# A change to a kernel

A Trainium2 kernel in raw Bass. Each change is traced through the code before it is run; then its result is given, and at the end why.

## The inputs

From the reference program:

~~~python
D_MODEL = 1024
BATCH = 1
SEQ = 1024
DEPTH = 2
DEC_BATCH = 8
DEC_SEQ = 16
PAST_LEN = 1024
CHUNK = 64
Q_BLOCK = 128
N_EVEN = (DEPTH + 1) // 2
N_ODD = DEPTH // 2
DN_ALPHA = (2.0 * DEPTH) ** 0.25
DN_BETA = (8.0 * DEPTH) ** -0.25
LN_EPS = 1e-5
NORM_EPS = 1e-6
ROPE_THETA = 500000.0
MLA_HEADS = 8
MLA_Q_LORA = 256
MLA_KV_LORA = 256
MLA_NOPE = 64
MLA_ROPE = 32
MLA_V = 64
MLA_SCALE = (MLA_NOPE + MLA_ROPE) ** -0.5
RET_HEADS = 8
RET_DK = 64
RET_DV = 64
RET_THETA = 10000.0
GLA_HEADS = 4
GLA_DK = 64
GLA_DV = 128
GLA_LOW_RANK = 16
GLA_GATE_NORM = 16.0
SWA_HEADS = 8
SWA_KV_HEADS = 2
SWA_GROUP = SWA_HEADS // SWA_KV_HEADS
SWA_HD = 64
WINDOW = 128
WINDOW_CHUNKS = WINDOW // CHUNK
SWA_ROT = SWA_HD // 4
SWA_SCALE = SWA_HD ** -0.5
D_FF = 2816
CONV_W = 3
EVEN_SIZES = (MLA_Q_LORA, MLA_KV_LORA, MLA_ROPE, RET_HEADS * RET_DK, RET_HEADS * RET_DK, RET_HEADS * RET_DV, RET_HEADS * RET_DV)
IN_EVEN = sum(EVEN_SIZES)
IN_ODD = sum(ODD_SIZES)
~~~

The reference program's inputs, by name, type and shape:

~~~text
x_prompt: float32 [1, 1024, 1024]
x_sample: float32 [8, 16, 1024]
cache_mla_ckv: float32 [1, 8, 1024, 256]
cache_mla_kpe: float32 [1, 8, 1024, 32]
state_ret: float32 [1, 8, 8, 64, 64]
state_gla: float32 [1, 8, 4, 64, 128]
cache_swa_k: float32 [1, 8, 128, 2, 64]
cache_swa_v: float32 [1, 8, 128, 2, 64]
state_ffn_conv: float32 [2, 8, 2, 5632]
w_in_even: float32 [1, 1024, 2592]
mla_q_norm: float32 [1, 256]
mla_w_uq: float32 [1, 256, 768]
mla_kv_norm: float32 [1, 256]
mla_w_ukv: float32 [1, 256, 1024]
ret_norm: float32 [1, 512]
w_out_even: float32 [1, 1024, 1024]
w_in_odd: float32 [1, 1024, 2320]
gla_w_a2: float32 [1, 16, 256]
gla_b_a: float32 [1, 256]
gla_norm: float32 [1, 512]
swa_sinks: float32 [1, 8]
w_out_odd: float32 [1, 1024, 1024]
ffn_w_up: float32 [2, 1024, 5632]
ffn_conv_w: float32 [2, 3, 5632]
ffn_conv_b: float32 [2, 5632]
ffn_w_down: float32 [2, 2816, 1024]
ln_mix_g: float32 [2, 1024]
ln_mix_b: float32 [2, 1024]
ln_ffn_g: float32 [2, 1024]
ln_ffn_b: float32 [2, 1024]
~~~

## The kernel

This version passes the check below. Parts that the changes do not touch are left out, as marked.

~~~python
from contextlib import contextmanager
import numpy as np
import concourse.bass as bass
from concourse import mybir
F = mybir.dt.float32
R = mybir.dt.float32r
ACT = mybir.ActivationFunctionType
ALU = mybir.AluOpType
AX = mybir.AxisListType
P = 128
D = 1024
KD = D // P
# ... lines 13 to 26 left out
FF = 2816
NJ = FF // P
# ... lines 29 to 60 left out
class Split:
    def __init__(self, c, name, n, width, src, ring=4, base=None):
# ... lines 63 to 71 left out
        self.w_hi = c.sem(name + "_hi_done")
# ... lines 73 to 77 left out
    def make_hi(self, act, i=0, ks=None):
        for k in ks or range(self.n):
            act.wait_ge(self.ld[k % self.ring], i * (self.n // self.ring) * 16 + (k // self.ring + 1) * 16)
            self.c.nc.scalar.activation(self.hi[:, k, :], self.raw[:, k % self.ring, :], ACT.Copy).then_inc(self.w_hi, 1)
# ... lines 82 to 84 left out
    def make_lo(self, eng, ops, half, i=0, ks=None):
        for k in ks or range(half, self.n, 2):
            eng.wait_ge(self.w_hi, i * self.n + k + 1)
            ops.tensor_tensor(self.lo[:, k, :], self.raw[:, k % self.ring, :],
                              self.hi[:, k, :].bitcast(F), ALU.subtract).then_inc(self.w_split[half], 1)
    def wait(self, pe, k, i=0):
# ... lines 91 to 103 left out
def phase_latents(c, M):
# ... lines 105 to 112 left out
    names = ("hi", "w_hi", "x_lo", "w_lo_pool", "w_lo_dve", "projected", "evacuated", "transposed", "latT_ready", "kpe_projected", "kpe_ready",
# ... lines 114 to 133 left out
    with nc.Block() as block:
        @block.sync
        def _(sp):
            arrive(lambda t: sp.dma_start(c.XM[:, t, :], A["xT"][t]).then_inc(xld[t], 16),
                   lambda k: sp.dma_start(raw(k), A["w_lat"][k]).then_inc(wld[k], 16))
            sp.dma_start(M.wk[:], A["w_uk"][0:2].rearrange("h p s n -> p s h n")).then_inc(M.wl, 16)
            sp.dma_start(M.wq[:], A["w_uq"][0:2].rearrange("h p s n -> p h s n")).then_inc(M.wl, 16)
# ... lines 141 to 152 left out
        def _(pool):
            for k in range(0, KD, 2):
                pool.wait_ge(wh, k + 1)
                nc.gpsimd.tensor_tensor(wlo[:, k, :], raw(k), whi[:, k, :].bitcast(F), ALU.subtract).then_inc(wlp, 1)
# ... lines 157 to 248 left out
        def _(dve):
            link = Chain(dve, dch)
            def lo_x(t):
                dve.wait_ge(xh, t + 1)
                ts = slice(t * P, (t + 1) * P)
                nc.vector.tensor_tensor(c.xTl[:, :, ts], rawx(t), c.xTh[:, :, ts].bitcast(F), ALU.subtract).then_inc(xlo, 1)
            def lo_w(k):
                if k % 2:
                    dve.wait_ge(wh, k + 1)
                    nc.vector.tensor_tensor(wlo[:, k, :], raw(k), whi[:, k, :].bitcast(F), ALU.subtract).then_inc(wlv, 1)
            def mean(n):
                h = ss[:, 2 * HALVES[n].start:2 * HALVES[n].stop]
                dve.wait_ge(ev, HALVES[n].stop)
                nc.vector.tensor_scalar(h, h, 1.0 / 256, NORM_EPS, ALU.mult, ALU.add).then_inc(rs_in, 1)
# ... lines 263 to 270 left out
            def kpe(g):
# ... lines 272 to 275 left out
                link(nc.vector.tensor_tensor(M.KT[64:96, xs], M.KT[64:96, xs], tmp[64:96, :], ALU.add))
# ... lines 277 to 288 left out
def phase_mla_prompt(c, M):
# ... lines 290 to 293 left out
    wq, wk, wl = M.wq, M.wk, M.wl
# ... lines 295 to 333 left out
    with nc.Block() as block:
        @block.sync
        def _(sp):
            def load(r):
                h = slice(2 * r, 2 * r + 2)
                sp.wait_ge(pa, index(r - 1, "q", 1, 2) + 1)
                sp.dma_start(wk[:], A["w_uk"][h].rearrange("h p s n -> p s h n")).then_inc(wl, 16)
                sp.dma_start(wq[:], A["w_uq"][h].rearrange("h p s n -> p h s n")).then_inc(wl, 16)
# ... lines 342 to 365 left out
        def _(pe):
            def piece(j):
# ... lines 368 to 372 left out
                else:
                    pe.wait_ge(wl, 32 * r + 32)
# ... lines 375 to 491 left out
        def _(dve):
            link = Chain(dve, dch)
            def piece(j):
# ... lines 495 to 502 left out
                link(nc.vector.tensor_tensor(q, q, tmp[64:96, :], ALU.add))
# ... lines 504 to 533 left out
def phase_mla_sample(c, M, W):
# ... lines 535 to 566 left out
    def ge(eng, sem, v):
        if not isinstance(v, int) or v > 0:
            eng.wait_ge(sem, v)
# ... lines 570 to 579 left out
    with nc.Block() as block:
        @block.gpsimd
        def _(pool):
            for started in (otr, otd):
                pool.sem_inc(started, 1)
            def kpe_lo(b, s):
                pool.wait_ge(khi, b + 1)
                nc.gpsimd.tensor_tensor(k3[s][32:64], kraw[s][32:64, 0:PAST], k3[s][32:64].bitcast(F), ALU.subtract).then_inc(ksp, 1)
# ... lines 588 to 624 left out
        def _(pe):
            def step(b, s, now, last1, last2):
                if now:
                    pe.wait_ge(qsp, b + 1)
                    ge(pe, ex, b)
# ... lines 630 to 714 left out
        def _(dve):
# ... lines 716 to 722 left out
            def queries_lo(b, s):
                dve.wait_ge(qhi, b + 1)
                nc.vector.tensor_tensor(ql[:, s], qb[:, s], qh[:, s].bitcast(F), ALU.subtract)
                nc.vector.tensor_tensor(q3[64:96, s], qpb[64:96, s, :], q3[64:96, s].bitcast(F), ALU.subtract).then_inc(qsp, 1)
            def keys_lo(b, s, which=range(4)):
                for n in which:
                    i = PIECES[n]
                    dve.wait_ge(chi, 4 * b + n + 1)
                    nc.vector.tensor_tensor(cacheL[s][i], cacheT[s][i], cacheH[s][i].bitcast(F), ALU.subtract).then_inc(csp, 1)
# ... lines 732 to 764 left out
class MixWeights:
# ... lines 766 to 772 left out
    def at(self, name, offset, shape, dt=F):
        assert offset % 32 == 0 and offset + 4 * int(np.prod(shape[1:])) <= self.size, name
        return self.c.nc.alloc_sbuf_tensor_at(name, shape, dt, offset=self.base + offset)
# ... lines 776 to 784 left out
    def make_lo(self, eng, ops, k, done):
        eng.wait_ge(self.mwd, k + 1)
        ops.tensor_tensor(self.w[:, k, 1], self.raw(k), self.w[:, k, 0].bitcast(F), ALU.subtract).then_inc(done, 1)
def phase_linear(c, block, ret, X, G):
# ... lines 789 to 818 left out
    S = c.sb(tag + "_state", [DK, 3, P])
# ... lines 820 to 836 left out
    if True:
# ... lines 838 to 1039 left out
        def _(dve):
            link = Chain(dve, dch)
            hs = lambda ap: ap.unsqueeze(1).broadcast_to([P, 4, ap.shape[-1]])
            def make_lo(i, ks):
                for k in ks:
                    dve.wait_ge(w.w_hi, i * KD + k + 1)
                    nc.vector.tensor_tensor(w.lo[:, k, :], w.raw[:, k % w.ring, :], w.hi[:, k, :].bitcast(F),
                                            ALU.subtract).then_inc(w.w_split[1], 1)
            def rotate(n):
                i, t = n // NT, n % NT
                dve.wait_ge(vgr, n + 1)
                if ret:
# ... lines 1052 to 1055 left out
                    link(nc.vector.tensor_tensor(ta[:], ta[:], tb[:], ALU.add))
# ... lines 1057 to 1064 left out
            def mask_and_state(n):
# ... lines 1066 to 1069 left out
                if t < TP:
# ... lines 1071 to 1076 left out
                    if ret:
                        link(nc.vector.tensor_tensor(tS[:], PS[:, 6, 0:P], S[:, n % 3, :], ALU.add))
                        link(nc.vector.scalar_tensor_tensor(S[:, (n + 1) % 3, :], tS[:], rG[:, i, 0:1], blk[:], ALU.mult, ALU.mult))
                    else:
                        link(nc.vector.tensor_scalar(tS[:], PS[0:DK, 6, 0:P], G.dec[:, d + 1:d + 2], None, ALU.mult))
                        link(nc.vector.scalar_tensor_tensor(S[:, (n + 1) % 3, :], S[:, n % 3, :], G.dec[:, d + 2:d + 3],
                                                            tS[:], ALU.mult, ALU.add))
                    dve.sem_inc(sr, 1)
                else:
# ... lines 1086 to 1089 left out
                    link(nc.vector.tensor_tensor(SN[:].rearrange("p b v -> p (b v)"), PS[0:DK, 6:8, :].rearrange("p b n -> p (b n)"),
                                                 S0[0:DK].rearrange("p b v -> p (b v)"), ALU.add))
# ... lines 1092 to 1107 left out
            def centre(i, tiles):
# ... lines 1109 to 1113 left out
                if ret:
                    link(nc.vector.tensor_reduce(out=heads(tiles), in_=o, axis=AX.X, op=ALU.add))
                    link(nc.vector.tensor_scalar(heads(tiles), heads(tiles), -1.0 / dv, None, ALU.mult))
                    link(nc.vector.tensor_tensor(o, o, stats_of(tiles), ALU.add))
            def spread(i, tiles):
# ... lines 1119 to 1121 left out
                link(nc.vector.tensor_reduce(out=heads(tiles), in_=big, axis=AX.X, op=ALU.add))
                nc.vector.tensor_scalar(heads(tiles), heads(tiles), 1.0 / dv, NORM_EPS, ALU.mult, ALU.add).then_inc(sti, 1)
# ... lines 1124 to 1169 left out
def phase_swa(c, G):
# ... lines 1171 to 1219 left out
    with nc.Block() as block:
# ... lines 1221 to 1545 left out
        def _(dve):
            link = Chain(dve, dch)
            hs = lambda ap: ap.unsqueeze(1).broadcast_to([P, 5, ap.shape[-1]])
            def make_lo(i, ks):
                for k in ks:
                    dve.wait_ge(w.w_hi, i * KD + k + 1)
                    nc.vector.tensor_tensor(w.lo[:, k, :], w.raw[:, k % w.ring, :], w.hi[:, k, :].bitcast(F),
                                            ALU.subtract).then_inc(w.w_split[1], 1)
            def rotate(n):
# ... lines 1555 to 1566 left out
                nc.vector.tensor_tensor(dst[:, :, 0:16], ta[:], tb[:], ALU.add).then_inc(qkr, 1)
            def halves_lo(n):
                i, t = where(n)
                dve.wait_ge(qkT, n + 1)
                for odd in range(2):
                    own = slice(64 * odd, 64 * odd + 64)
                    nc.vector.tensor_tensor(Q2[0:HD, slot(t), :, odd, :], PS[own, 2, 0:2 * P].rearrange("p (q n) -> p q n", q=2),
                                            Q1[own, slot(t), :, odd, :].bitcast(F), ALU.subtract)
                nc.vector.tensor_tensor(K1[HD:P, t, :], PS[0:64, 2, 2 * P:3 * P], K1[0:HD, t, :].bitcast(F), ALU.subtract).then_inc(qkl, 1)
            def take(m):
# ... lines 1577 to 1580 left out
                link(nc.vector.tensor_tensor(rs[:, m % 2, r], rs[:, m % 2, r], es[:, m % 2, r], ALU.add))
                link(nc.vector.reciprocal(ri[:, m % 2, r], rs[:, m % 2, r]))
            def attend(m):
# ... lines 1584 to 1594 left out
                nc.vector.tensor_tensor(es[:, m % 2, r], s, nm[:, m % 2, r], ALU.add).then_inc(nms, 1)
# ... lines 1596 to 1629 left out
            for s in range(SLOTS):
# ... lines 1631 to 1641 left out
                if s == 15:
                    dve.wait_ge(ln, 1)
                    dve.wait_ge(lgk, NT)
                    nc.vector.scalar_tensor_tensor(G.eN[:].rearrange("p t n -> p (t n)"), G.eN[:].rearrange("p t n -> p (t n)"), 0.0,
                                                   G.eB[:].rearrange("p t n -> p (t n)"), ALU.min, ALU.subtract).then_inc(gt, 1)
# ... lines 1647 to 1653 left out
            for k in range(1, KD, 2):
                dve.wait_ge(G.w.w_hi, k + 1)
                nc.vector.tensor_tensor(G.w.lo[:, k, :], G.w.raw[:, k % 4, :], G.w.hi[:, k, :].bitcast(F), ALU.subtract).then_inc(G.w.w_split[1], 1)
class Norm:
# ... lines 1658 to 1690 left out
    def centre(self, dve, link, t):
        x = self.c.XM[:, t, :]
        link(self.nc.vector.scalar_tensor_tensor(x, x, self.mv[:, t % 2, 0:1], self.gain, ALU.subtract, ALU.mult))
    def finish(self, dve, link, t, done):
# ... lines 1695 to 1697 left out
        self.nc.vector.scalar_tensor_tensor(x, x, mv, self.bias, ALU.mult, ALU.add).then_inc(done, 1)
# ... lines 1699 to 1701 left out
        self.nc.scalar.activation(x, x, ACT.Identity, bias=self.nb[:, t % 2:t % 2 + 1], scale=self.mv[:, t % 2, 1:2]).then_inc(self.nd, 1)
    def scale(self, pool, t):
        pool.wait_ge(self.nd, t + 1)
        x = self.c.XM[:, t, :]
        self.nc.gpsimd.tensor_tensor(x, x, self.gain, ALU.mult).then_inc(self.gd, 1)
    def add_bias(self, eng, ops, t, done=None):
        eng.wait_ge(self.gd, t + 1)
        x = self.c.XM[:, t, :]
        ops.tensor_tensor(x, x, self.bias, ALU.add).then_inc(done or self.xr, 1)
def phase_trunk(c, block, layer, m, L):
    nc, A, PS = c.nc, c.A, c.PS
    tag = f"tk{layer}_"
    more = layer == 0
    AS_IS = 4 if layer == 0 else 0
    xTh, xTl, XM = c.xTh, c.xTl, c.XM
    if nc.sbuf_base < m.base + m.size:
        c.sb(tag + "fence", [P, (m.base + m.size - nc.sbuf_base + 3) // 4])
    xin = m.at(tag + "xin", 0, [P, 2, D])
    mgb = m.at(tag + "mix_gb", 8192, [P, 2, D])
    cv = m.at(tag + "c", 0, [P, 2, UW])
    gf = m.at(tag + "g", 9376, [P, TOK])
    W7 = m.at(tag + "w7", 16384, [P, 7, 2, 512], R)
    t1 = m.at(tag + "t1", 32768, [P, 4, 576])
    u = m.at(tag + "u", 45056, [P, 2, UW])
    old = m.at(tag + "old", 54432, [P, 2, NJ * 16])
    new = m.at(tag + "new", 57248, [P, 2, NJ * 18])
    T4 = m.at(tag + "t4", 60416, [P, 2, 4, 576], R)
    s1 = m.at(tag + "s1", 78848, [P, 2, 320])
    wraw = m.at(tag + "wraw", 81920, [P, 2, D])
    Sw = m.at(tag + "sums", 90112, [P, 4, 512])
    mx8 = m.at(tag + "mixT_last", 90112, [P, 2, KD, P], R)
    cw = m.at(tag + "cw", 98304, [P, 2, NJ * 4])
# ... lines 1734 to 1740 stand in the diff
    gAB = ((m.at(tag + "g_even0", 60416, [P, 2, TOK], R), m.at(tag + "g_even1", 69632, [P, 2, TOK], R)),
           (m.at(tag + "g_odd0", 0, [P, 2, TOK], R), m.at(tag + "g_odd1", 49152, [P, 2, TOK], R)))
    graw = (m.at(tag + "graw0", 83456, [P, TOK]), m.at(tag + "graw1", 78848, [P, TOK]))
    draw = (m.at(tag + "draw0", 88064, [P, D]), m.at(tag + "draw1", 92160, [P, D]))
    rest = nc.alloc_sbuf_tensor_at(tag + "resid", [P, NT, D], F, offset=c.places["xT_hi"])
    fg = m.at(tag + "ffn_gain", 9216, [P, D])
    fb = m.at(tag + "ffn_bias", 88064, [P, D])
    mnorm = Norm(c, tag + "m_", mgb[:, 0, :], mgb[:, 1, :])
    fnorm = Norm(c, tag + "f_", fg[:], fb[:])
    resid = A["x_in"] if layer == 0 else A["x1"]
    dst = A["x1"] if layer == 0 else A["o_y"]
    flat = lambda a, b: PS[:, a:b, :].rearrange("p b n -> p (b n)")
    names = ("gb_loaded", "x_used", "mix_transposed", "mixT_hi", "mixT_ready", "last_half", "projected",
             "x_transposed", "xT_hi", "xT_ready", "dve")
    (gl_, xu, mt, mh, ml, lh, om, xt, xh, xlo, dch) = (c.sem(tag + s) for s in names)
    asis = c.sem(tag + "mix_as_is")
    xl = [c.sem(f"{tag}x_loaded{s}") for s in range(2)]
    xk = [c.sem(f"{tag}x_kept{t}") for t in range(NT)]
    mws = (m.mwp, m.mwv)
    names = ("consts", "a_loaded", "b_loaded", "up_hi", "up_split", "up_done", "u_taken",
             "xT_kept", "t_ready", "t_hi", "t_lo", "t_dve", "w_sums", "w_hi", "w_lo", "product", "act_taken", "dve_taken",
             "c0_ready", "conv_done", "halo_ready", "state_kept", "silu_done", "g_ready", "g_stored", "conv_link")
    (cl, la, lb, uh, us, um, ur, xf, tq, th, tl, tch, sd, wh, wl, pr, ea, ev,
     c0, cvd, hl, sk, si, gr, gst, cch) = (c.sem(tag + s) for s in names)
    names = ("d0_loaded", "d1_loaded", "g0_loaded", "g1_loaded", "dg_hi", "lo_pool", "lo_dve", "rest_loaded", "down_done", "added", "rest_added",
             "stored", "fdve", "fgb_loaded", "fx_transposed", "fxT_hi", "fxT_ready", "y_stored", "odd_normed")
    (d0l, d1l, g0l, g1l, dgh, dlp, dlv, rl, dm, ad, ra, outs, fch, fgl, fxt, fxh, fxlo, ys, fodd) = (c.sem(tag + s) for s in names)
    lab = (la, lb)
    LAST = NJ - 1
    STD = 1
    LOOP = NJ - STD - 2
    ORDER0 = ((1, 0), (1, 1), (0, 0), (0, 1), (1, 2), (1, 3), (0, 2), (0, 3))
# ... lines 1773 to 1783 left out
    def ge(eng, sem, v):
        if not isinstance(v, int) or v > 0:
            eng.wait_ge(sem, v)
# ... lines 1787 to 1825 left out
    T2x, T3x, T4x = ([x[:, hl_] for hl_ in range(2)] for x in (T2, T3, T4))
    A11, A12, S2, S3, A22, S1, S4 = range(7)
    PRODUCTS = ((A11, X11), (A12, X21), (S2, T2x), (S3, T3x), (A22, T4x), (S1, T1x), (S4, X22))
    FREED = (-8, -7, -6, -4, -2, -1, 0, None, None, 1, 2, 3, 4, 5)
    if True:
        @block.sync
        def _(sp):
            def raw(j, order=(0, 1)):
                for ab in order:
                    sp.dma_start(wraw[:, ab, :], pick(A["w_up"][layer, :, ab], j)).then_inc(lab[ab], 16)
# ... lines 1836 to 1841 left out
            def next_raw(w):
                sp.wait_ge(wl, 7 * (w - STD) + 5)
                sp.wait_ge(sd, 4 * (w - STD) + 4)
# ... lines 1845 to 1883 left out
            sp.wait_ge(wl, 7 * (LAST - STD + 1))
# ... lines 1885 to 1889 left out
            sp.wait_ge(ev, 14 * (LAST - STD) + 4)
# ... lines 1891 to 1896 left out
            sp.wait_ge(pr, 14 * (LAST - STD + 1))
# ... lines 1898 to 1912 left out
        def _(pool):
            for k in range(0, KD, 2):
                m.make_lo(pool, nc.gpsimd, k, m.mwp)
            def split_up(j, ab):
                pool.wait_ge(uh, 2 * j + 2 - ab)
                out = W7[:, 2 - 2 * ab:4 - 2 * ab]
                nc.gpsimd.tensor_tensor(out[:, :, 1], wraw[:, ab, :].rearrange("p (s n) -> p s n", s=2), out[:, :, 0].bitcast(F), ALU.subtract).then_inc(us, 1)
            def halos(j):
                for ab in (1, 0):
                    ge(pool, cvd, 2 * j - ab)
                    halo = u[:, ab, US:].rearrange("p (b t) -> p b t", b=NB)[:, :, 0:2]
                    nc.gpsimd.tensor_copy(halo, old[:, ab, cols(j, 16, 16)].rearrange("p (b t) -> p b t", b=NB)).then_inc(hl, 1)
            def keep_state(j, ab):
                if isinstance(j, int) and j < STD:
                    pool.wait_ge(ur, (6, 8)[1 - ab])
                else:
                    pool.wait_ge(ev, 14 * (j - STD) + 14 - 3 * ab)
                keep = new[:, ab, cols(j, 18, 18)]
                nc.gpsimd.tensor_copy(keep[:, 0:2], u[:, ab, SEQ:SEQ + 2])
                nc.gpsimd.tensor_copy(keep[:, 2:18].rearrange("p (b t) -> p b t", b=NB),
                                      u[:, ab, US:].rearrange("p (b t) -> p b t", b=NB)[:, :, ST:ST + 2]).then_inc(sk, 1)
            def w_lo(j, i):
                pool.wait_ge(wh, 7 * (j - STD) + i + 1)
                src = {A11: wraw[:, 0, 0:512], A12: wraw[:, 0, 512:D], A22: wraw[:, 1, 512:D]}.get(i)
                if src is None:
                    src = Sw[:, (S1, S2, S3, S4).index(i), :]
                nc.gpsimd.tensor_tensor(W7[:, i, 1], src, W7[:, i, 0].bitcast(F), ALU.subtract).then_inc(wl, 1)
            pool.wait_ge(gl_, 32)
            for t in range(NT - 1):
                mnorm.scale(pool, t)
            split_up(0, 1)
            split_up(0, 0)
            mnorm.scale(pool, NT - 1)
            pool.wait_ge(om, NT)
# ... lines 1947 to 1955 stand in the diff
                w_lo(1, i)
            for i in (A11, A12):
                w_lo(2, i)
            keep_state(1, 1)
            for i in (S2, S3, A22, S1, S4):
                w_lo(2, i)
            keep_state(1, 0)
            with pool.Fori(0, LOOP) as r:
                j = r + 2
                halos(j)
                for i in range(5):
                    w_lo(j + 1, i)
                keep_state(j, 1)
                for i in (5, 6):
                    w_lo(j + 1, i)
                keep_state(j, 0)
            def split_pair(p):
                pool.wait_ge(dgh, 4 * p + 1)
                nc.gpsimd.tensor_tensor(dAB[p % 2][:, 0, 1], draw[0][:], dAB[p % 2][:, 0, 0].bitcast(F), ALU.subtract).then_inc(dlp, 1)
                pool.wait_ge(dgh, 4 * p + 3)
                nc.gpsimd.tensor_tensor(gAB[p % 2][0][:, 1], graw[0][:], gAB[p % 2][0][:, 0].bitcast(F), ALU.subtract).then_inc(dlp, 1)
            halos(LAST)
            split_pair(0)
            keep_state(LAST, 1)
            keep_state(LAST, 0)
            for p in range(1, PAIRS):
                split_pair(p)
            pool.wait_ge(fgl, 32)
            for t in range(NT - len(WHOLE)):
                fnorm.scale(pool, t)
                if not by_dve(t):
                    fnorm.add_bias(pool, nc.gpsimd, t)
        @block.tensor
        def _(pe):
# ... lines 1990 to 1994 left out
                    last = nc.tensor.transpose(PS[:, k // 4, (k % 4) * P:(k % 4 + 1) * P], XM[:, t, k * P:(k + 1) * P], c.ident[:])
                last.then_inc(mt, 1)
            def x_t(t):
                pe.wait_ge(mnorm.xr, t + 1)
                if t == NT - 2:
                    pe.wait_ge(xu, NT - 1)
                elif t:
                    done = t - 1 if t == NT - 1 else t
                    pe.wait_ge(xlo, done)
                    pe.wait_ge(xf, done)
                for k in range(KD):
                    last = nc.tensor.transpose(PS[:, x_banks(t) + k // 4, (k % 4) * P:(k % 4 + 1) * P], XM[:, t, k * P:(k + 1) * P], c.ident[:])
                last.then_inc(xt, 1)
            def mix_part(t, half, k):
                if t == 0:
                    pe.wait_ge(mws[k % 2], k // 2 + 1)
                return mm3(nc, PS[:, 2 + 2 * (t % 2) + half, :], (mixT(0, k, t), mixT(1, k, t)), (m.w[:, k, 0, half, :], m.w[:, k, 1, half, :]),
                           k == 0, k == KD - 1)
            def mix(t, half):
                for k in range(KD):
                    last = mix_part(t, half, k)
                return last
            def up_part(ab, g, bank):
                n, at = WIDTH[g // 2], 576 * (g % 2) + AT[g // 2]
                for k in range(KD):
                    s, ks = 2 - 2 * ab + k // 4, slice(k % 4 * P, k % 4 * P + P)
                    last = mm3(nc, PS[:, bank, 0:n], (W7[:, s, 0, ks], W7[:, s, 1, ks]), (xTh[:, k, at:at + n], xTl[:, k, at:at + n]),
                               k == 0, k == KD - 1)
                last.then_inc(um, 1)
            def products(j, first=False):
                jj = j - STD
# ... lines 2026 to 2032 stand in the diff
                            pe.wait_ge(ea, 2 * jj + q - 6)
                        elif q < 7 and first:
                            pe.wait_ge(ur, (3, 4, 7, 8, 8, 8, 8)[q])
                            if q == 4:
                                pe.wait_ge(xf, NT)
                        else:
                            pe.wait_ge(ev, 14 * jj + FREED[q])
                        n, at = WIDTH[p], AT[p]
                        for k in range(4):
                            ks = slice(k * P, k * P + P)
                            last = mm3(nc, PS[:, q % 7, 0:n], (W7[:, s, 0, ks], W7[:, s, 1, ks]), (x[0][:, k, at:at + n], x[1][:, k, at:at + n]),
                                       k == 0, k == 3)
                        last.then_inc(pr, 1)
            def half_down(out, q, i, t, half, first, last):
                cs = slice(half * 512, half * 512 + 512)
                return mm3(nc, out, (gAB[q][i][:, 0, tile(t)], gAB[q][i][:, 1, tile(t)]), (dAB[q][:, i, 0, cs], dAB[q][:, i, 1, cs]), first, last)
            def have_pair(p):
                pe.wait_ge(dlp, 2 * p + 2)
                pe.wait_ge(dlv, 2 * p + 2)
            def down(p, q):
                have_pair(p)
                for n in range(HALVES):
                    ge(pe, ad, HALVES * p + n - 5)
                    if isinstance(p, int) and p == 0 and n < 6:
                        pe.wait_ge(ev, 14 * (LAST - STD + 1) + FREED[n])
                    for i in range(2):
                        last = half_down(PS[:, n % 6, :], q, i, n // 2, n % 2, i == 0, i == 1)
                    last.then_inc(dm, 1)
            def f_t(t):
                pe.wait_ge(*normed(t))
                if t == 4:
# ... lines 2064 to 2138 left out
        def _(act):
# ... lines 2140 to 2158 left out
            def hi_up(j, ab, done):
                act.wait_ge(lab[ab], 16 * j + 16)
                ge(act, um, done)
                nc.scalar.activation(W7[:, 2 - 2 * ab:4 - 2 * ab, 0], wraw[:, ab, :].rearrange("p (s n) -> p s n", s=2), ACT.Copy).then_inc(uh, 1)
            def take(j, p):
# ... lines 2164 to 2166 left out
                if j:
                    act.wait_ge(cvd, 2 * j - ab)
                    act.wait_ge(sk, 2 * j - ab)
                to_u(ab, g // 2, g % 2, lambda out, view: nc.scalar.activation(out, view(PS[:, bank, :]), ACT.Copy)).then_inc(ur, 1)
            def w_hi(j, i):
                jj = j - STD
                src = {A11: wraw[:, 0, 0:512], A12: wraw[:, 0, 512:D], A22: wraw[:, 1, 512:D]}.get(i)
                if src is None:
                    n = (S1, S2, S3, S4).index(i)
                    act.wait_ge(sd, 4 * jj + n + 1)
                    src = Sw[:, n, :]
                elif i == A11:
                    act.wait_ge(la, 16 * j + 16)
                elif i == A22:
                    act.wait_ge(lb, 16 * j + 16)
                if isinstance(j, int) and j == STD:
                    act.wait_ge(um, 6 if i in (A11, A12) else 8)
                    if i >= 4:
                        act.wait_ge(tl, 4)
                else:
                    act.wait_ge(pr, 14 * jj - 14 + 2 * i + 2)
                nc.scalar.activation(W7[:, i, 0], src, ACT.Copy).then_inc(wh, 1)
            def centre_tap(j, ab):
                if isinstance(j, int) and j < STD:
                    act.wait_ge(ur, (6, 8)[1 - ab])
                else:
                    act.wait_ge(ev, 14 * (j - STD) + 14 - 3 * ab)
                act.wait_ge(hl, 2 * j + 2 - ab)
                ge(act, gr, j)
                nc.scalar.activation(cv[:, ab, 2:], u[:, ab, 2:], ACT.Identity, bias=cw[:, ab, col4(j, 3)], scale=cw[:, ab, col4(j, 2)]).then_inc(c0, 1)
            def silu(j):
                act.wait_ge(cvd, 2 * j + 2)
                nc.scalar.activation(cv[:, 0, 2:], cv[:, 0, 2:], ACT.Silu).then_inc(si, 1)
            def keep_s1(j, p):
                act.wait_ge(pr, 14 * (j - STD) + p + 1)
                if not isinstance(j, int) or j > STD:
                    act.wait_ge(ev, 14 * (j - STD) - 11 + p)
                nc.scalar.activation(s1[:, p, 0:WIDTH[p]], PS[:, p, 0:WIDTH[p]], ACT.Copy).then_inc(ea, 1)
            def t3_hi():
# ... lines 2206 to 2215 stand in the diff
                act.wait_ge(((d0l, d1l), (g0l, g1l))[g][i], 16 * p + 16)
                if isinstance(p, int) and p == 0:
                    act.wait_ge(pr, 14 * (LAST - STD) + (10 if g else 8))
                elif isinstance(p, int) and p == 1:
                    act.wait_ge(gr, NJ)
                    act.wait_ge(sk, 2 * NJ)
                    if n == 3:
                        act.wait_ge(outs, 16)
                else:
                    act.wait_ge(dm, HALVES * p - HALVES)
                return i, g
            def dg_pair(p, q, ns=range(4)):
                for n in ns:
                    i, g = dg_hi(p, n)
                    if g:
                        nc.scalar.activation(gAB[q][i][:, 0], graw[i][:], ACT.Copy).then_inc(dgh, 1)
                    else:
                        nc.scalar.activation(dAB[q][:, i, 0], draw[i][:], ACT.Copy).then_inc(dgh, 1)
            mix_hi(0)
            act.wait_ge(L.pv, NT * 4)
            act.wait_ge(L.s1r, 4)
            m.make_hi(act, 3)
            m.make_hi(act, 4)
            L.finish_stats()
            m.make_hi(act, 5)
            act.wait_ge(L.td, L.norms)
            m.make_hi(act, 6)
            m.make_hi(act, 7)
            for t in range(NT):
                if t + 1 < NT:
                    mix_hi(t + 1)
                if t >= 3:
                    x_hi(t - 3)
                    x_keep(t - 3)
                if t == NT - 1:
                    act.wait_ge(lh, 1)
                    hi_up(0, 1, 0)
                    hi_up(0, 0, 0)
                mnorm.root(act, t)
                mnorm.normalise(act, t)
            x_hi(NT - 3)
            x_keep(NT - 3)
            for p in range(8):
                take(0, p)
                if p in (0, 2):
# ... lines 2261 to 2276 stand in the diff
            act.wait_ge(um, 8)
            nc.scalar.activation(T1x[0], t1[:], ACT.Copy).then_inc(th, 1)
            silu(0)
            for i in (A22, S1, S4):
                w_hi(1, i)
            w_hi(2, A11)
            w_hi(2, A12)
            centre_tap(1, 1)
            for i in (S2, S3, A22, S1, S4):
                w_hi(2, i)
            centre_tap(1, 0)
            def window(j):
                keep_s1(j, 0)
                keep_s1(j, 1)
                silu(j - 1)
            with act.Fori(0, LOOP) as r:
                j = r + 2
                window(j)
                for i in range(5):
                    w_hi(j + 1, i)
                centre_tap(j, 1)
                for i in (5, 6):
                    w_hi(j + 1, i)
                centre_tap(j, 0)
            window(LAST)
            dg_pair(0, 0)
            centre_tap(LAST, 1)
            centre_tap(LAST, 0)
            silu(LAST)
            dg_pair(1, 1)
            with act.Fori(0, (PAIRS - 3) // 2) as r:
# ... lines 2308 to 2324 left out
        def _(dve):
# ... lines 2326 to 2328 left out
            def mix_lo(t):
# ... lines 2330 to 2333 left out
                if AS_IS:
                    nc.vector.tensor_tensor(mixT(1, slice(0, AS_IS), t), by_k(XM[:, t, 0:AS_IS * P]),
                                            mixT(0, slice(0, AS_IS), t).bitcast(F), ALU.subtract)
                if t == 0:
                    dve.wait_ge(mh, 1)
                nc.vector.tensor_tensor(mixT(1, slice(AS_IS, KD), t), by_k(flat(AS_IS // 4, 2)),
                                        mixT(0, slice(AS_IS, KD), t).bitcast(F), ALU.subtract).then_inc(ml, 1)
            def x_lo(t):
                dve.wait_ge(xh, t + 1)
                b = x_banks(t)
                nc.vector.tensor_tensor(placed(xTl, slice(0, KD), t), from_k(flat(b, b + 2), t), placed(xTh, slice(0, KD), t).bitcast(F), ALU.subtract).then_inc(xlo, 1)
            mix_lo(0)
            m.make_lo(dve, nc.vector, 1, m.mwv)
            L.norm_late(0)
            m.make_lo(dve, nc.vector, 3, m.mwv)
            L.norm_late(1)
            m.make_lo(dve, nc.vector, 5, m.mwv)
            m.make_lo(dve, nc.vector, 7, m.mwv)
            for t in range(NT):
                if t + 1 < NT:
                    mix_lo(t + 1)
                if t >= 3:
                    x_lo(t - 3)
                if t >= 1:
                    mnorm.add_bias(dve, nc.vector, t - 1)
                dve.wait_ge(om, t + 1)
                dve.wait_ge(xl[t % 2], 16 * (t // 2 + 1))
                link(nc.vector.scalar_tensor_tensor(XM[:, t, :], xin[:, t % 2, :], ALPHA, flat(2 + 2 * (t % 2), 4 + 2 * (t % 2)), ALU.mult, ALU.add))
                dve.sem_inc(xu, 1)
                mnorm.stats(dve, link, t)
                mnorm.rstd(dve, link, t)
            x_lo(NT - 3)
            x_lo(NT - 2)
            mnorm.add_bias(dve, nc.vector, NT - 1)
            x_lo(NT - 1)
            tlink = Chain(dve, tch)
            f32 = lambda ap: ap.bitcast(F)
            def sums(out, a, b, ks=slice(0, 4)):
                at = slice(0, ks.stop - ks.start)
# ... lines 2373 to 2383 stand in the diff
            sums(t3, x22, x12)
            dve.sem_inc(tq, 1)
            for part, ks in zip(t2, SUMMED):
                sums(part, x22, of_sum(t1), ks)
            dve.sem_inc(tq, 1)
            for part, ks in zip(t2, SUMMED):
                sums(t4[:, ks], x21, of_sum(part, ks.start), ks)
            dve.sem_inc(tq, 1)
            def conv(j, ab, tap):
                i = 2 * j + 2 - ab
                if tap:
                    dve.wait_ge(c0, i)
                    nc.vector.scalar_tensor_tensor(cv[:, ab, 2:], u[:, ab, 1:UW - 1], cw[:, ab, col4(j, 1)], cv[:, ab, 2:], ALU.mult, ALU.add).then_inc(cch, 1)
                else:
                    dve.wait_ge(cch, i)
                    nc.vector.scalar_tensor_tensor(cv[:, ab, 2:], u[:, ab, 0:UW - 2], cw[:, ab, col4(j, 0)], cv[:, ab, 2:], ALU.mult, ALU.add).then_inc(cvd, 1)
            def gate(j):
                dve.wait_ge(si, j + 1)
                dve.wait_ge(cvd, 2 * j + 2)
                ge(dve, gst, 16 * j)
                nc.vector.tensor_tensor(gf[:, 0:SEQ], cv[:, 0, 2:US], cv[:, 1, 2:US], ALU.mult)
                new_a, new_b = (cv[:, ab, US:].rearrange("p (b t) -> p b t", b=NB)[:, :, 2:] for ab in range(2))
                nc.vector.tensor_tensor(gf[:, SEQ:].rearrange("p (b t) -> p b t", b=NB), new_a, new_b, ALU.mult).then_inc(gr, 1)
            def t_lo(n, x, full):
# ... lines 2408 to 2427 stand in the diff
                jj = j - STD
                dve.wait_ge(pr, 14 * jj + 3 + p)
                dve.wait_ge(ea, 2 * jj + 1 + p)
                dve.wait_ge(sk, 2 * j)
                to_u(0, p, 0, lambda out, view: plus(1, p, out, view, view(s1[:, p, :]))).then_inc(ev, 1)
            def take_u2(j, p):
                dve.wait_ge(pr, 14 * (j - STD) + 5 + p)
                to_u(0, p, 1, lambda out, view: plus(2, p, out, view, view(s1[:, p, :]))).then_inc(ev, 1)
            def take_u3(j, p):
                jj = j - STD
                dve.wait_ge(pr, 14 * jj + 7 + p)
                dve.wait_ge(ev, 14 * jj + 3 + p)
                last = plus(3, p, prompt_u(1, p, 1), as_prompt, prompt_u(0, p, 1))
                if p:
                    last = plus(3, p, sample_u(1, 1), as_sample, sample_u(0, 1))
                last.then_inc(ev, 1)
            def take_21(j, p):
                jj = j - STD
                dve.wait_ge(pr, 14 * jj + 9 + p)
                dve.wait_ge(ev, 14 * jj + 5 + p)
                last = plus(4, p, prompt_u(1, p, 0), as_prompt, prompt_u(1, p, 1))
                if p:
                    last = plus(4, p, sample_u(1, 0), as_sample, sample_u(1, 1))
                last.then_inc(ev, 1)
            def take_22(j, p):
                dve.wait_ge(pr, 14 * (j - STD) + 11 + p)
                to_u(1, p, 1, lambda out, view: plus(5, p, out, view, out)).then_inc(ev, 1)
            def take_u4(j, p):
                to_u(0, p, 1, lambda out, view: plus(5, p, out, view, out)).then_inc(ev, 1)
            def take_12(j, p):
                jj = j - STD
                dve.wait_ge(pr, 14 * jj + 13 + p)
                dve.wait_ge(ev, 14 * jj + 10 + 2 * p)
                to_u(0, p, 1, lambda out, view: plus(6, p, out, view, out)).then_inc(ev, 1)
            def window(j, nxt=True):
                take_11(j, 0)
                take_11(j, 1)
                take_u2(j, 0)
                take_u2(j, 1)
                if nxt:
                    w_sum(j + 1, 0)
                take_u3(j, 0)
                if nxt:
                    w_sum(j + 1, 1)
                take_u3(j, 1)
                if nxt:
                    w_sum(j + 1, 2)
                take_21(j, 0)
                if nxt:
                    w_sum(j + 1, 3)
                take_21(j, 1)
            def take_p5(j):
                for p in range(2):
                    take_22(j, p)
                    take_u4(j, p)
            def window_end(j):
                take_12(j, 0)
                conv(j, 1, 1)
                take_12(j, 1)
                conv(j, 1, 0)
# ... lines 2488 to 2504 stand in the diff
            gate(0)
            take_u3(1, 0)
            take_u3(1, 1)
            take_21(1, 0)
            take_21(1, 1)
            take_p5(1)
            for n in range(4):
                w_sum(2, n)
            window_end(1)
            with dve.Fori(0, LOOP) as r:
                window(r + 2)
                take_p5(r + 2)
                window_end(r + 2)
            def d_lo(p, q):
                dve.wait_ge(dgh, 4 * p + 2)
                nc.vector.tensor_tensor(dAB[q][:, 1, 1], draw[1][:], f32(dAB[q][:, 1, 0]), ALU.subtract).then_inc(dlv, 1)
            def g_lo(p, q):
                dve.wait_ge(dgh, 4 * p + 4)
                nc.vector.tensor_tensor(gAB[q][1][:, 1], graw[1][:], f32(gAB[q][1][:, 0]), ALU.subtract).then_inc(dlv, 1)
            def add(p, n, first=False):
                dve.wait_ge(dm, HALVES * p + n + 1)
                x = XM[:, n // 2, n % 2 * 512:n % 2 * 512 + 512]
                if first:
                    nc.vector.tensor_copy(x, PS[:, n % 6, :]).then_inc(ad, 1)
                else:
                    nc.vector.tensor_tensor(x, x, PS[:, n % 6, :], ALU.add).then_inc(ad, 1)
            def add_rest(p, t):
                dve.wait_ge(ad, HALVES * p + 2 * t + 2)
                nc.vector.scalar_tensor_tensor(XM[:, t, :], rest[:, t, :], ALPHA, XM[:, t, :], ALU.mult, ALU.add).then_inc(ra, 1)
            def pair(p, q):
                for n in range(HALVES):
                    add(p, n, isinstance(p, int) and p == 0)
# ... lines 2537 to 2549 left out
            conv(LAST, 1, 1)
            take_12(LAST, 1)
            conv(LAST, 1, 0)
            conv(LAST, 0, 1)
            conv(LAST, 0, 0)
# ... lines 2555 to 2564 left out
            def tail_add(t):
                dve.wait_ge(dm, ADDED + t + 1)
                b = 2 * tail_pair(t)
                nc.vector.tensor_tensor(XM[:, t, :], XM[:, t, :], flat(b, b + 2), ALU.add).then_inc(ad, 1)
            def f_lo(t):
                dve.wait_ge(fxh, t + 1)
                nc.vector.tensor_tensor(xTl[:, :, tile(t)], by_k(flat(f_banks(t), f_banks(t) + 2)), f32(xTh[:, :, tile(t)]), ALU.subtract).then_inc(fxlo, 1)
# ... lines 2572 to 2593 left out
def build(nc, A, mask_columns, stages=99):
    c = Ctx(nc, A)
    c.at = mask_columns
# ... lines 2597 to 2609 left out
    with nc.cleanup_on_exit():
        M = Bag()
# ... lines 2612 to 2617 left out
        M.wl = c.sem("mla_w_loaded")
# ... lines 2619 to 2668 left out
        parts, at = [], 0
# ... lines 2670 to 2776 left out
def returned(o):
    y = o["o_y"].reshape(TOK, D)
    kpe = o["o_kpe"].T
    conv = o["o_conv"].reshape(2, P, 2, NJ, 18)
    conv = conv.transpose(0, 4, 2, 3, 1).reshape(2, 18, 2 * FF)
# ... lines 2782 to 2789 left out
    return (c(y[:SEQ].reshape(1, SEQ, D)), c(y[SEQ:].reshape(NB, ST, D)), o["o_ckv_p"].reshape(1, 1, SEQ, 256),
            c(kpe[:SEQ]).reshape(1, 1, SEQ, ROPE), o["o_ret_p"][None, None], o["o_gla_p"][None, None], c(kp), c(vp),
            c(conv[:, :2]).reshape(2, 1, 2, 2 * FF), o["o_ckv_s"].reshape(1, NB, ST, 256), c(kpe[SEQ:]).reshape(1, NB, ST, ROPE),
            o["o_ret_s"][None], o["o_gla_s"][None], c(ks), c(vs), c(conv[:, 2:]).reshape(2, NB, 2, 2 * FF))
# ... lines 2794 to 2808 left out
~~~

## The check

Each version is built for the chip and then run in the instruction-level simulator with its race detector on. The run must end, and the outputs must be finite and agree with the reference within bounds. A version can fail by a data race, a semaphore race, a deadlock, NaN or inf, wrong values, a read of memory that it has not written, or a refusal by the build. The simulator fills memory that was never written with NaN and refuses most reads of bytes that still belong to an earlier tile. The race detector takes semaphore waits and drains, with what follows from them, as order. Queue order serves between TensorE's matmuls and transposes, except in the row-tile case below; on another engine it does not order a compute instruction's write after an earlier compute instruction's read, whatever the distance. It also counts as data races, when nothing orders them, two engines on one PSUM bank and 32-partition quadrant, reads included; two matmuls from different row tiles of one tiling mode into one bank and quadrant; and two Pool instructions in which different Q7 cores both read or both write the same 16 partitions, the cores being counted from each operand's start partition. A wait on an engine's compute instruction covers its earlier compute instructions. Most reads of SBUF or PSUM bytes last written under another tensor's name are refused, padding included.

## Change 1, to the kernel above

~~~diff
--- before.py
+++ after.py
@@ -1734,7 +1734,7 @@
     over = c.places["x_or_mix"]
     T2 = nc.alloc_sbuf_tensor_at(tag + "t2", [P, 2, 4, 576], R, offset=over)
     T3 = nc.alloc_sbuf_tensor_at(tag + "t3", [P, 2, 4, 576], R, offset=over + 18432)
-    t2 = (m.at(tag + "t2_front", 90112, [P, 3, 576]), m.at(tag + "t2_end", 78848, [P, 1, 576]))
+    t2 = (m.at(tag + "t2_front", 9376, [P, 3, 576]), m.at(tag + "t2_end", 78848, [P, 1, 576]))
     t3 = m.at(tag + "t3_sum", 60416, [P, 4, 576])
     t4 = m.at(tag + "t4_sum", 69632, [P, 4, 576])
     dAB = (m.at(tag + "d_even", 16384, [P, 2, 2, D], R), m.at(tag + "d_odd", 32768, [P, 2, 2, D], R))
@@ -1947,9 +1947,11 @@
             nc.gpsimd.memset(u[:, :, 0:2], 0.0)
             pool.wait_ge(cl, 32)
             halos(0)
+            for i in (A11, A12):
+                w_lo(1, i)
             keep_state(0, 1)
             keep_state(0, 0)
-            for i in (A11, A12, S2, S3):
+            for i in (S2, S3):
                 w_lo(1, i)
             halos(1)
             for i in (A22, S1, S4):
@@ -2026,7 +2028,7 @@
                 for i, (s, x) in enumerate(PRODUCTS):
                     pe.wait_ge(wl, 7 * jj + s + 1)
                     if first and 2 <= i <= 5:
-                        pe.wait_ge(tl, max(i - 1, 2))
+                        pe.wait_ge(tl, i - 1)
                     for p in range(2):
                         q = 2 * i + p
                         if q in (7, 8):
@@ -2206,10 +2208,11 @@
                 act.wait_ge(tq, 4)
                 nc.scalar.activation(T3x[0], t3[:], ACT.Copy).then_inc(th, 1)
             def t2_hi():
+                act.wait_ge(tq, 4)
                 nc.scalar.activation(T2x[0][:, 0:3], t2[0][:], ACT.Copy)
                 nc.scalar.activation(T2x[0][:, 3:4], t2[1][:], ACT.Copy).then_inc(th, 1)
             def t4_hi():
-                act.wait_ge(tl, 1)
+                act.wait_ge(tl, 2)
                 nc.scalar.activation(T4x[0], t4[:], ACT.Copy).then_inc(th, 1)
             def dg_hi(p, n):
                 i, g = n % 2, n // 2
@@ -2261,16 +2264,17 @@
                     x_hi(NT - 2 + p // 2)
                 if p in (1, 3):
                     x_keep(NT - 2 + p // 2)
+                if p == 5:
+                    w_hi(1, A11)
+                    w_hi(1, A12)
+            w_hi(1, S2)
+            w_hi(1, S3)
             act.wait_ge(cl, 32)
             centre_tap(0, 1)
             centre_tap(0, 0)
-            w_hi(1, A11)
-            w_hi(1, A12)
+            t2_hi()
             t3_hi()
-            t2_hi()
-            w_hi(1, S2)
-            w_hi(1, S3)
-            act.wait_ge(tl, 2)
+            act.wait_ge(tl, 1)
             keep_s1(1, 0)
             keep_s1(1, 1)
             t4_hi()
@@ -2373,11 +2377,24 @@
                 main = nc.vector.tensor_tensor(in_tiles(out[:, at]), a(0, ks), b(0, ks), ALU.subtract)
                 tlink(main)
                 tlink(nc.vector.tensor_tensor(out[:, at, 512:576], a(1, ks), b(1, ks), ALU.subtract))
+            def w_sum(j, n):
+                jj = j - STD
+                a11, a12, a21, a22 = (wraw[:, ab, h * 512:h * 512 + 512] for ab in range(2) for h in range(2))
+                if n == 0:
+                    dve.wait_ge(la, 16 * j + 16)
+                    dve.wait_ge(lb, 16 * j + 16)
+                    ge(dve, wl, 7 * jj)
+                if n in (1, 3):
+                    dve.wait_ge(sd, 4 * jj + n)
+                x, y, op = ((a21, a22, ALU.add), (Sw[:, 0, :], a11, ALU.subtract), (a11, a21, ALU.subtract), (a12, Sw[:, 1, :], ALU.subtract))[n]
+                nc.vector.tensor_tensor(Sw[:, n, :], x, y, op).then_inc(sd, 1)
             def of_x(g, kh):
                 return lambda end, ks: (ends if end else whole)(g, kh, ks)
             def of_sum(ap, first=0):
                 return lambda end, ks: ap[:, ks.start - first:ks.stop - first, 512:576] if end else in_tiles(ap[:, ks.start - first:ks.stop - first])
             x11, x12, x21, x22 = (of_x(g, kh) for kh, g in ((0, 0), (0, 1), (1, 0), (1, 1)))
+            for n in range(4):
+                w_sum(1, n)
             dve.wait_ge(xf, NT)
             sums(t1, x12, x11)
             dve.sem_inc(tq, 1)
@@ -2408,20 +2425,9 @@
                 dve.wait_ge(th, n + 1)
                 nc.vector.tensor_tensor(x[1], full, f32(x[0]), ALU.subtract).then_inc(tl, 1)
             def t2_lo():
-                dve.wait_ge(th, 2)
+                dve.wait_ge(th, 1)
                 nc.vector.tensor_tensor(T2x[1][:, 0:3], t2[0][:], f32(T2x[0][:, 0:3]), ALU.subtract)
                 nc.vector.tensor_tensor(T2x[1][:, 3:4], t2[1][:], f32(T2x[0][:, 3:4]), ALU.subtract).then_inc(tl, 1)
-            def w_sum(j, n):
-                jj = j - STD
-                a11, a12, a21, a22 = (wraw[:, ab, h * 512:h * 512 + 512] for ab in range(2) for h in range(2))
-                if n == 0:
-                    dve.wait_ge(la, 16 * j + 16)
-                    dve.wait_ge(lb, 16 * j + 16)
-                    ge(dve, wl, 7 * jj)
-                if n in (1, 3):
-                    dve.wait_ge(sd, 4 * jj + n)
-                x, y, op = ((a21, a22, ALU.add), (Sw[:, 0, :], a11, ALU.subtract), (a11, a21, ALU.subtract), (a12, Sw[:, 1, :], ALU.subtract))[n]
-                nc.vector.tensor_tensor(Sw[:, n, :], x, y, op).then_inc(sd, 1)
             def plus(i, p, out, view, x):
                 return nc.vector.tensor_tensor(out, x, view(PS[:, (2 * i + p) % 7, :]), ALU.add)
             def take_11(j, p):
@@ -2488,17 +2494,16 @@
                 conv(j, 0, 1)
                 conv(j, 0, 0)
                 gate(j)
-            for ab in (1, 0):
-                conv(0, ab, 1)
-                conv(0, ab, 0)
-            t_lo(0, T3x, t3[:])
             t2_lo()
-            dve.wait_ge(tl, 2)
-            for n in range(4):
-                w_sum(1, n)
+            t_lo(1, T3x, t3[:])
+            for tap in (1, 0):
+                conv(0, 1, tap)
+            t_lo(2, T4x, t4[:])
+            for tap in (1, 0):
+                conv(0, 0, tap)
+            dve.wait_ge(cvd, 2)
             take_11(1, 0)
             take_11(1, 1)
-            t_lo(2, T4x, t4[:])
             t_lo(3, T1x, t1[:])
             take_u2(1, 0)
             take_u2(1, 1)
~~~

### Trace

1. The hunks, in order.
- H1: `t2[0]` moves from offset 90112 to 9376, 3×576×4 = 6912 bytes, so 9376..16288.
- H2 (Pool): `w_lo(1, A11/A12)` move ahead of `keep_state(0, ·)`; touches `wh`, `wl`, `W7` slots 0, 1, `wraw[:,0]`.
- H3 (PE): wait on `tl` becomes `i - 1`.
- H4 (ACT): `t2_hi` gains `tq >= 4`; `t4_hi` waits `tl >= 2`.
- H5 (ACT): `w_hi(1, A11/A12)` after `take(0, 5)`; `w_hi(1, S2/S3)` after the loop; `t2_hi` before `t3_hi`; `keep_s1` waits `tl >= 1`.
- H6 (DVE): `w_sum` defined earlier; `w_sum(1, 0..3)` issued before `dve.wait_ge(xf, NT)`; writes `Sw` (90112..98304), increments `sd`.
- H7 (DVE): `t2_lo` waits `th >= 1`; old `w_sum` definition removed.
- H8 (DVE): new order `t2_lo`, `t_lo(1, T3x)`, `conv(0,1)`, `t_lo(2, T4x)`, `conv(0,0)`, wait `cvd >= 2`, `take_11`.

2. Counts of `th` and `tl`. ACT: `t2_hi` gives th=1, `t3_hi` 2, `t4_hi` 3, the T1 copy 4. DVE: `t2_lo` waits 1, gives tl=1; `t_lo(1)` waits 2, tl=2; `t_lo(2)` waits 3, tl=3; `t_lo(3)` waits 4, tl=4. PE: i=2 (T2x) waits 1, i=3 (T3x) 2, i=4 (T4x) 3, i=5 (T1x) 4. Every pair matches.

3. Overlays among the T buffers. `T4` hi half is 60416..69632, over `t3`; `t4_hi` waits tl>=2, the last read of `t3`. `T4` lo half is 69632..78848, over `t4`, written in place as before, after th>=3. `s1` (78848..81408) lies over `t2[1]`; `keep_s1` follows tl>=1, which covers `t2_lo` and through th>=1 also `t2_hi`. `T2` hi over `x_or_mix` is behind `tq >= 4`, the same wait `t3_hi` gave it before. Closed.

4. New place of `t2[0]`, 9376..16288. It overlaps `mgb` (8192..16384) and `gf` (9376..13984), and begins just past `cv` (2×1172×4 = 9376 bytes, as `u` spans 45056..54432). The last `mgb` readers are Pool `mnorm.scale(NT-1)` and DVE `add_bias(NT-1)`, which waits `gd` and increments `xr`. Then `x_t(NT-1)` waits `xr`, and `x_lo(NT-1)` waits `xh`, which carries the order provided `x_hi` waits `xt` (left out). `gate(0)` writes `gf` after `si >= 1`; `silu(0)` follows `t4_hi`, which waited tl>=2. Closed.

5. Early `Sw` writes. The old `t2[0]` alias is gone. `mx8` shares 90112..98304; its last readers are the PE mix of the last tile. DVE waited `om >= NT` in its t loop. Closed.

6. Early `w_hi` writes to `W7`. `up_part(ab=1)` reads slots 0, 1; `ab=0` reads slots 2, 3. `ORDER0` ends ab=1 at part 6, so `um >= 6` frees slots 0, 1, and `um >= 8` frees 2, 3. Both waits stand in `w_hi`. The lo halves follow `wh`. Pool counts: wh 1, 2 for A11, A12; 3, 4 for S2, S3; `wl` increments keep index order. Closed.

7. Is there a cycle through the moved waits? ACT after `take(0,5)` waits `la >= 32`, the load of `raw(1)`. DVE `w_sum(1,0)` waits la, lb >= 32 before `xf`. The SP waits ahead of `raw(1)` are left out. ACT reaches p=5 after `x_keep(NT-1)` at p=3. `w_hi(1, S2)` waits sd>=2, which needs only the loads and `x_lo(NT-1)`. Pool `w_lo(1, A11)` waits wh>=1 after `halos(0)`, and `centre_tap(0)` needs hl=1, 2 from `halos(0)`, already issued. `t2_hi` waits tq>=4, all from DVE sums behind `xf`. `t_lo(2)` waits th>=3, so ACT must pass `keep_s1(1,0/1)`: pr>=1, 2. PE q=0, 1 need wl>=1 and ur>=3, 4, all available. `conv(0,1)` needs c0>=1, given before `t2_hi`. `silu(0)` needs cvd>=2, given by `conv(0,0,0)` before `take_11`. PE q=4 needs wl>=3: Pool `keep_state(0)` needs ur 6, 8, then wh>=3. No cycle in the printed lines.

8. `Sw` reuse and read chain. `w_sum(1,1)` waits sd>=1, `w_sum(1,3)` sd>=3. `w_sum(2,0)` waits wl>=7. Unchanged in count.

9. Overwrite of `u` by `take_11(1, p)` and later takes, against the reads of `conv(0, ·)` on DVE. Before, `conv(0)` came ahead of `t_lo`, and the wait `tl >= 2` covered them. Now `dve.wait_ge(cvd, 2)` stands before `take_11`, covering both tap-0 instructions and earlier ones. Pool's reads of `u` are covered by `sk >= 2`. ACT's `centre_tap(0)` reads are covered by `c0` waits. Closed.

10. Conv counts. `conv(0,1,·)`: i=1, c0>=1, cch>=1, cvd=1. `conv(0,0,·)`: i=2, c0>=2, cch>=2, cvd=2. Values as before.

11. `halos(1)` on Pool writes halo columns of `u`: ab=1 waits cvd>=1, ab=0 cvd>=2. It also follows Pool's own reads in `keep_state(0)`, which touch columns `SEQ:SEQ+2` and `ST:ST+2` of each sample, while halos write columns 0:2 from `US`. With US = SEQ+2 these are disjoint, so no order is needed.

12. Does PE start earlier and hit a PSUM bank still in use? A11 products now can start after wl>=1. q=0 writes bank 0 after ur>=3, q=1 bank 1 after ur>=4, q=2 ur>=7, q=3.. ur>=8. PE runs `products` after all eight `up_part`s in queue order. The banks of `take` and `x_banks` are left out. DVE `x_lo(NT-1)` reads PSUM banks of the x transposes. Previously wl>=1 came after `keep_state(0,0)` and `centre_tap`, carrying ur>=8. Now wl>=1 carries ur 6 instead of 8, and also `x_keep(NT-1)` and la. q=0 needs its bank's last reader to be take number 3 or earlier, which the constants (3, 4, 7, 8) state bank by bank. The operands X11 need `xTl` complete: the later `up_part`s read the same `xTl` columns and so precede with those waits. For banks 4..6 read by `x_lo`, q=4 waits tl>=1, which follows it on DVE. No printed conflict.

13. `cv` (0..9376) writes by `centre_tap(0)` keep their waits; ACT gains only earlier waits. `t1` (32768..41984) lies over `W7` slots 4..6; `w_hi` for i>=4 still waits tl>=4, which is still `t_lo(3, T1x)`. The DVE sums read `t1` earlier on the same engine and are covered.

14. Removed waits: DVE `tl >= 2` protected `Sw` over `t2[0]` (alias gone) and `u` (step 9). ACT `tl >= 2` became 1, enough by step 3. All new operands are SBUF fp32 at legal engines; 9376 is a multiple of 32.

15. Weighing. No printed line shows a fault. The riskiest new accesses are the write of `t2[0]` over `mgb`, closed by the `xr`, `xt`, `xh` chain before `x_lo(NT-1)`, and the earlier `w_sum(1, ·)`, closed by `om >= NT`. The remaining exposure lies in the omitted SP waits before `raw(1)` and the omitted bank map. The forecast is a pass.

Verdict before the run: it passes the check (chance of passing: 77 in 100).

### Result

The version passed the check. It also gave the right result on a Trainium2 chip.

## Why change 1 passed

A near version failed with a data race:

~~~text
RaceCondition: Single-core race (core 0)
WRITE(tk0_u_7343) without proper synchronization with prior op READ(tk0_u_7343) which is DVE instruction #978, but this WRITE is only synchronized with DVE instructions through #977.
[cut]
~~~

From that version to this one:

~~~diff
--- before.py
+++ after.py
@@ -2502,4 +2502,5 @@
             for tap in (1, 0):
                 conv(0, 0, tap)
+            dve.wait_ge(cvd, 2)
             take_11(1, 0)
             take_11(1, 1)
~~~

The exposed place is the rewrite of `u` on the Vector engine after the reordered first window. `conv(0, 0, 0)` reads `u[:, 0, 0:UW - 2]` and increments `cvd` to 2, and the next instruction, `take_11(1, 0)`, writes `u`. Before the change, `t_lo(0, T3x, ...)`, `t2_lo()` and `dve.wait_ge(tl, 2)` stood between them, and that wait covered all earlier DVE instructions. The change removes that wait and moves the ab=0 convs to the end, directly before `take_11`.

The rule comes from the check: outside TensorE, queue order does not order a compute instruction's write after an earlier compute instruction's read, and a wait on an engine's compute instruction covers its earlier compute instructions. `dve.wait_ge(cvd, 2)` waits on exactly that last reader.

The near version lacks the line. Its message names a WRITE of `tk0_u_7343` synchronized with DVE only through #977, against READ #978. These numbers fit `conv(0, 0, 1)`, covered by the `cch >= 2` wait, and `conv(0, 0, 0)`, whose only signal is `cvd`. The first write of `u` after that read is `take_11(1, 0)`. Its printed body waits on `pr`, `ea` and `sk` only and writes through `to_u(0, p, 0, ...)`, a helper that is left out.

The Trainium skill, "VectorE: DVE Perf Modes", warns of same-engine read-after-write. It does not state this write-after-read case. No chip run of the near version is shown.

The trace in hindsight. Step 9 decided it: it found the lost `tl >= 2` cover for `u` and closed it with `dve.wait_ge(cvd, 2)`. Step 4 has a false number, which step 13 repeats: `gate` gives US = SEQ+2 = 1026 and 18 columns for each of 8 samples, so UW = 1170, not 1172, and `cv` ends at 9360, not 9376. `t2[0]` still begins past `cv`, so the conclusion stands.

Step 15 ranked `t2[0]` over `mgb` and the early `w_sum(1, ·)` as riskiest. The access that the near version broke was the `u` write of step 9.

Among the steps resting on left-out lines:
- Step 4: `x_hi` waiting on `xt`.
- Step 7: the SP waits before `raw(1)`.
- Step 9: the body of `to_u`.
- Steps 4 and 11: the definitions of UW and US; the shapes in `gate` give 1170 and SEQ+2.
- Step 12: the bank map and the `xTl` waits.

The pass settles these doubts for the check: no cycle, no bank conflict, no stale read.

To carry over. When a reorder removes or moves an engine's wait on its own semaphore, list every earlier read on that engine that the wait covered. Check that each later write to those bytes, as `take_11` to `u`, still stands behind a wait on the last reader's increment or on that of a later compute instruction of the engine, or behind an explicit drain.
